# A change to a kernel

A Trainium2 kernel in raw Bass. Each change is traced through the code before it is run; then its result is given, and at the end why.

## The inputs

From the reference program:

~~~python
D_MODEL = 1024
BATCH = 1
SEQ = 512
DEPTH = 2
GRID_W = 64
CTX_LEN = 256
ROPE_BASE = 10000.0
Q_BLOCK = 128
EPS = 1e-6
MLA_HEADS = D_MODEL // 128
MLA_NOPE = 64
MLA_ROPE = 32
MLA_QK = MLA_NOPE + MLA_ROPE
MLA_V = 64
Q_LORA = 3 * D_MODEL // 8
KV_LORA = D_MODEL // 4
MLA_IN = Q_LORA + KV_LORA + MLA_ROPE
CONV_CH = D_MODEL // 2
CONV_K = 31
EVEN_IN = MLA_IN + 2 * CONV_CH
EVEN_OUT = MLA_HEADS * MLA_V + CONV_CH
RW_N = 64
RW_HEADS = D_MODEL // 128
RW_DIM = RW_HEADS * RW_N
DECAY_LORA = 64
ICLR_LORA = 64
GATE_LORA = 128
SHIFT_K = 3
RW_IN = 3 * RW_DIM + 2 * DECAY_LORA + 2 * ICLR_LORA + GATE_LORA
GN_EPS = 64e-5
NA_HEADS = D_MODEL // 128
NA_DIM = 64
WIN_H = 8
WIN_W = 16
NA_IN = 3 * NA_HEADS * NA_DIM
ODD_IN = RW_IN + NA_IN
ODD_OUT = RW_DIM + NA_HEADS * NA_DIM
N_EXPERTS = 16
D_EXPERT = D_MODEL
EC_FACTOR = 2
N_HEADS = 16
HEAD_DIM = D_MODEL // N_HEADS
HD = N_HEADS * HEAD_DIM
ROT_DIM = HEAD_DIM // 4
ROPE_THETA = 500000.0
N_KV_GROUPS = 2
CMP_LEN = 32
def setup_inputs(seed=0):
    out = dict(first_inputs(seed))
    for name, value in second_inputs(seed + 1).items():
        if name != "x":
            out[name + "_2"] = value
    return out
def setup_inputs(seed=0):
    import zlib
    import numpy as np
    out = dict(_drawn_inputs(seed))
    spreads = {}
    factors = {'norm1_g': 3.21,
     'mla_q_norm': 8.0,
     'mla_kv_norm': 7.194,
     'mla_q_g': 8.0,
     'mla_k_g': 8.0,
     'cv_dw_b': 5.405,
     'cv_ln_g': 4.174,
     'cv_ln_b': 8.0,
     'rw_w2': 4.635,
     'rw_k_k': 4.117,
     'rw_k_a': 3.308,
     'rw_r_k': 2.944,
     'rw_gn_g': 5.622,
     'rw_gn_b': 8.0,
     'na_q_g': 8.0,
     'na_k_g': 8.0,
     'na_rpb': 6.93,
     'a_norm_2': 4.938,
     'a_b_f_2': 2.942,
     'a_q_gain_2': 8.0,
     'a_k_gain_2': 7.623,
     'kv_norm_2': 8.0,
     'kc_pe_2': 8.0,
     'vc_pe_2': 63.198,
     'kc_gain_2': 8.0,
     'ks_gain_2': 8.0,
     'kw_gain_2': 8.0,
     'b_norm_2': 8.0,
     'b_b_gate_2': 49.39,
     'b_q_gain_2': 8.0,
     'f_norm_2': 2.744,
     'f_conv_b_2': 5.716}
    for name, (base, spread) in spreads.items():
        noise = np.random.default_rng([zlib.crc32(name.encode()), seed]).standard_normal(out[name].shape)
        drawn = base * np.exp(spread * noise) if base else spread * noise
        out[name] = __import__('jax').numpy.asarray(drawn.astype(out[name].dtype))
    for name, factor in factors.items():
        out[name] = (out[name] * factor).astype(out[name].dtype)
    return out
~~~

## The kernel

This version passes the check below. Parts that the changes do not touch are left out, as marked.

~~~python
from collections import namedtuple
from contextlib import ExitStack
import concourse.bass as bass
import numpy as np
from concourse import mybir
F32 = mybir.dt.float32
F32R = mybir.dt.float32r
I32 = mybir.dt.int32
ALU = mybir.AluOpType
ACT = mybir.ActivationFunctionType
AX_X = mybir.AxisListType.X
P = 128
D = 1024
KD = D // P
SEQ = 512
CTX = 256
LT = SEQ // P
CT = CTX // P
NT = LT + CT
TOK = SEQ + CTX
# ... lines 21 to 37 left out
    def sb(self, name, shape, dt=F32):
        return self.ctx.enter_context(self.nc.sbuf_tensor(f"{name}_{Stage.turn}", shape, dt))
    def ps(self, name, shape, dt=F32):
        return self.ctx.enter_context(self.nc.psum_tensor(f"{name}_{Stage.turn}", shape, dt))
    def sem(self, name):
        s = self.nc.alloc_semaphore(f"{name}_{Stage.turn}", num=self.next)
        self.next += 1
        self.sems.append(s)
        return s
# ... lines 47 to 53 left out
class Chain:
    def __init__(self, eng, sem):
        self.eng, self.sem, self.n = eng, sem, 0
    def __call__(self, ins):
        self.n += 1
        ins.then_inc(self.sem, 1)
        self.eng.wait_ge(self.sem, self.n)
def load_all(nc, pairs, ahead=(), ahead_landed=None, mod=None):
    with Stage(nc) as st:
        landed = st.sem("landed")
# ... lines 64 to 84 left out
        sums = st.sb("ada_sums", [P, 2, W])
        mod = st.sb("mod", [2, NCH * D])
        bias = st.sb("ada_bias", [2, NCH * D])
        ps = [st.ps(f"sums_ps{i}", [P, W]) for i in range(2)]
        pm = [st.ps(f"mod_ps{i}", [P, W]) for i in range(2)]
        pt = st.ps("modT_ps", [P, 2 * KD, 2])
        landed = [st.sem(f"ada_landed{i}") for i in range(NL)]
# ... lines 92 to 99 left out
        summed = st.sem("chunk_summed")
        kept = st.sem("chunk_kept")
# ... lines 102 to 185 left out
        self.landed = [nc.alloc_semaphore(f"{name}_landed{i}", num=Stage.LONG + 20 + low + i) for i in range(len(sources))]
# ... lines 187 to 191 left out
    def __init__(self, nc, ctx, mods, groups, before, sums=None, per=4):
        self.nc, self.before, self.mods, self.per = nc, before, mods, per
# ... lines 194 to 199 left out
        self.b, self.rows = mods["b"], mods["rows"]
        self.ring = ctx.enter_context(nc.sbuf_tensor(f"ada_ring_{before}", [P, 4, 2, 512], F32))
        self.part = ctx.enter_context(nc.sbuf_tensor(f"ada_part_{before}", [P, 512], F32))[:, :]
        self.sums = ctx.enter_context(nc.sbuf_tensor(f"ada_rows_{before}", [2, per, 512], F32))[:, :, :] \
            if sums is None else sums
        sems = mods["sems"]
        self.landed = sems[:4]
        self.bias_landed, self.used, self.sums_kept, self.summed, self.kept, self.stored = sems[4:]
# ... lines 208 to 227 left out
    def partial(self, pe, c, ps):
        pe_mm = self.nc.tensor.matmul
        done = self.before + c
        if done >= 2:
            pe.wait_ge(self.sums_kept, done - 1)
        acc = ps[c % 2]
        for g in range(4):
            pe.wait_ge(self.landed[g], 16 * (done + 1))
            for k in range(2):
                c0 = 32 * (g % 2 * 2 + k)
                mm = pe_mm(acc[c0:c0 + 32, :], self.padded[:, 2 * g + k, :], self.ring[:, g, k, :], start=g < 2, stop=g >= 2,
                           tile_position=(0, c0), skip_group_check=True)
            mm.then_inc(self.used, 1)
    def total(self, pe, c, ps):
        pe_mm = self.nc.tensor.matmul
        done = self.before + c
        if done >= 2:
            pe.wait_ge(self.kept, done - 1)
        pe.wait_ge(self.sums_kept, done + 1)
        pe.wait_ge(self.bias_landed, 16 * self.biases)
        r, out = self.slot(c), ps[2 + c % 2][0:2, :]
        pe_mm(out, self.select, self.part, start=True, stop=False)
        pe_mm(out, self.ident[r, r], self.sums[r, c % 4, :], start=False, stop=True).then_inc(self.summed, 1)
# ... lines 251 to 282 left out
    tiles = [t for s in segments for t in range(s[0], s[0] + s[1])]
# ... lines 284 to 290 left out
        rt = st.sb("root", [P, n])
        rs = st.sb("inverse_root", [P, n])
        ps = [st.ps(f"turn_ps{i}", [P, 512]) for i in range(4)]
        squared = st.sem("squared")
        mean_ready = st.sem("mean_ready")
        root_ready = st.sem("root_ready")
# ... lines 297 to 299 left out
        kept = st.sem("kept")
# ... lines 301 to 303 left out
        part = st.sb("low_unshifted", [P, 4, 512]) if shifted else None
        units = [(first, count, gain, shift, k) for first, count, gain, shift in segments for k in range(K)]
        mod_ps = [st.ps(f"ada_ps{i}", [P, 512]) for i in range(4 if mod is not None else 0)]
# ... lines 307 to 414 left out
    before = [sum(len(units(p)) for p in pieces[:c]) for c in range(len(pieces) + 1)]
# ... lines 416 to 418 left out
        ps = [st.ps(f"lin_ps{i}", [P, 512]) for i in range(NB)]
        landed = [st.sem(f"w_landed{i}") for i in range(RING)] if early is None else early.landed
# ... lines 421 to 426 left out
        summed = st.sem("summed")
        kept = st.sem("kept")
        chained = st.sem("chained")
# ... lines 430 to 535 left out
    tiles = sorted(column)
# ... lines 537 to 546 left out
    before = [sum(len(units(p)) for p in pieces[:c]) for c in range(len(pieces) + 1)]
# ... lines 548 to 551 left out
        part = st.sb("shifted", [P, 2, HK, P]) if shifted else None
        ss, rs, eps = st.sb("sum_squares", [P, nt]), st.sb("inverse_root", [P, nt]), st.sb("eps", [P, 1])
        shapes = [normed_heads[c][0].shape for c in order]
        wide = [P, max([z[1] for z in shapes], default=1), max([z[2] for z in shapes], default=1)]
        sq = st.sb("head_squares", wide + [HD]) if heads else None
        hs, hr = (st.sb(f"head_{n}", [P, 2] + wide[1:]) if heads else None for n in ("sums", "roots"))
# ... lines 558 to 560 left out
        ps = [st.ps(f"lin_ps{i}", [P, 512]) for i in range(NB)]
        tp = [st.ps(f"turn_ps{i}", [P, HK, P]) for i in range(4)]
        landed = [st.sem(f"w_landed{i}") for i in range(RING)] if early is None else early.landed
        beside_done = st.sem("beside_done")
        eps_ready, squared, root_ready = st.sem("eps_ready"), st.sem("squared"), st.sem("root_ready")
# ... lines 566 to 568 left out
        summed, kept, chained = st.sem("summed"), st.sem("kept"), st.sem("chained")
# ... lines 570 to 850 left out
    wh, wl, xn, row = bufs
    HK, NL, NC = KD // 2, 2, 4
    wv = w.rearrange("(g k p) n -> g p k n", p=P, k=HK)
    chunks = [(c0, g) for c0 in (0, 512) for g in range(2)]
    with Stage(nc) as st:
        land, landed = early.land, early.landed
        first, second = st.sb("first_squares", [P, LT]), st.sb("second_squares", [P, LT])
        rs, eps, table = st.sb("inverse_root", [P, LT]), st.sb("eps", [P, 1]), st.sb("root_table", [P, 1])
        ps = [[st.ps(f"out_ps{i}_{t}", [P, 512]) for t in range(LT)] for i in range(2)]
        hi_ready, split, used = st.sem("w_hi_ready"), st.sem("w_split"), st.sem("chunk_used")
        ffn_hi = st.sem("ffn_w_hi_ready")
        summed, kept = st.sem("rows_summed"), st.sem("rows_kept")
        squared, total, root_ready = st.sem("squared"), st.sem("squares_added"), st.sem("root_ready")
        eps_ready, row_landed = st.sem("eps_ready"), st.sem("gain_landed")
        normed, turned = st.sem("rows_normed"), st.sem("halves_turned")
        rows_hi, rows_lo = st.sem("halves_hi_ready"), st.sem("halves_lo_ready")
        chained = st.sem("chained")
# ... lines 868 to 1017 left out
def head_norm(nc, z, tiles, heads, dim, gain, pre=None, rope=None, scale=1.0, mod=None, pieces=()):
    n = len(tiles)
    with Stage(nc) as st:
        sq = st.sb("squares", [P, n, heads, dim])
        ss = st.sb("sum_squares", [P, n, heads])
        rt = st.sb("root", [P, n, heads])
        assembled = st.sem("assembled")
        squared = st.sem("squared")
        mean_ready = st.sem("mean_ready")
        root_ready = st.sem("root_ready")
        normed = st.sem("normed")
        gained = st.sem("gained")
        chained = st.sem("chained")
        mod_ps = [st.ps(f"ada_ps{i}", [P, 512]) for i in range(4 if mod is not None else 0)]
# ... lines 1032 to 1102 left out
        ps = [st.ps(f"turn_ps{i}", [P, 512]) for i in range(4)]
        turned = st.sem("turned")
        kept = st.sem("kept")
# ... lines 1106 to 1154 left out
        ps = [st.ps(f"stack_ps{i}", [P, 512]) for i in range(4)]
# ... lines 1156 to 1158 left out
        kept = st.sem("kept")
# ... lines 1160 to 1197 left out
def paired_attention(nc, groups, ident, early=None, spare=None, bias_landed=None, beside=None):
    units = [u for g in groups for u in g[1]]
# ... lines 1200 to 1206 left out
    chunks, first = [], []
# ... lines 1208 to 1215 left out
        ps = [st.ps(f"score_ps{i}", [P, BANKS, 512]) for i in range(NS)]
# ... lines 1217 to 1224 left out
        one = st.sb("one", [P, 1])
# ... lines 1226 to 1231 left out
        inv = st.sem("inverse_ready")
# ... lines 1233 to 1235 left out
        summed = st.sem("values_summed")
# ... lines 1237 to 1393 left out
        chained = st.sem("chained")
# ... lines 1395 to 1419 left out
    sums = [(c, sequences[i]) for c, i in parts]
# ... lines 1421 to 1436 left out
    sums = [(c, sequences[i]) for c, i in parts]
# ... lines 1438 to 1467 left out
        rt = st.sb("root", [P, NT])
        xn = st.sb("normed", [P, 3, W])
        rows = [st.ps(f"rows_ps{t}", [P, W]) for t in range(NT)]
# ... lines 1471 to 1474 left out
        root_ready = st.sem("root_ready")
        normed = st.sem("normed")
        back = st.sem("columns_turned")
        kept = st.sem("kept")
        chained = st.sem("chained")
# ... lines 1480 to 1932 left out
        def sb(name, shape, c=ctx):
            return c.enter_context(nc.sbuf_tensor(name, shape, F32))
# ... lines 1935 to 2055 left out
def wkv_direction(nc, back, LW, CC, AD, U, kk, V, YT, BS, S, em, etm, mid, spare, spare2, cst):
# ... lines 2057 to 2071 left out
    with Stage(nc) as st:
# ... lines 2073 to 2197 left out
        def _(dve):
# ... lines 2199 to 2221 left out
            def inverse_start(s):
# ... lines 2223 to 2228 left out
                for g in range(2):
                    dve.wait_ge(sm["gram_z"], 2 * s + g + 1)
                    chain(tt(Zb[g][:, :, :], b4(bz[g]), wide(lvT[:, 0, :]), ALU.mult))
                    tt(Zb[g][:, :, :], Zb[g][:, :, :], wide(eye), ALU.add).then_inc(sm["inv_start"], 1)
# ... lines 2233 to 2247 left out
            def output_rows(s):
                c0 = order[s]
                dve.wait_ge(sm["y_done"], lats[s] + 1)
                tt(sl(YT, c0), sl(YT, c0), yp, ALU.add).then_inc(sm["y_read"], 1)
            def masked(to, mask, sem, sem_kept, count):
                for g in range(2):
                    dve.wait_ge(sm[sem], count + g + 1)
                    tt(to[g][:, :, :], v4(m[g]), wide(mask), ALU.mult).then_inc(sm[sem_kept], 1)
# ... lines 2256 to 2264 left out
            for s in range(NCHUNK):
# ... lines 2266 to 2272 left out
                for n in range(LC):
                    i = 2 * LC * s + 2 * n
                    for g in range(2):
# ... lines 2276 to 2280 left out
                        if n < LC - 1:
                            tt(Zb[g][:, :, :], Zb[g][:, :, :], b4(bz[g]), ALU.add).then_inc(sm["z_kept"], 1)
                            tt(X[g][:, :, :], X[g][:, :, :], b4(bx[g]), ALU.add).then_inc(sm["x_kept"], 1)
# ... lines 2284 to 2299 left out
                for g in range(2):
                    tt(X[g][co, :, :], X[g][co, :, :], b4(bx[g])[co], ALU.add)
                    tt(Z[s % 2][g][co, :, co], Zb[g][co, :, :], b4(bz[g])[co], ALU.add).then_inc(sm["x_kept"], 1)
# ... lines 2303 to 2308 left out
        def _(pe):
# ... lines 2310 to 2314 left out
            def gram(banks, lhs, rh, sem):
                for h in range(8):
                    q, g = h // 2, h % 2
                    ins = mm(banks[g][:, q * P:(q + 1) * P], hd(lhs, h), hd(rh, h), start=True, stop=True,
                             skip_group_check=True)
# ... lines 2320 to 2331 left out
            def solve(s):
                if lat[s]:
                    output_before(s, 0)
                pe.wait_ge(sm["x_kept"], 2 * LC * (s + 1))
                pe.wait_ge(sm["z_full"], 2 * (s + 1))
                for h in range(8):
                    ins = mm(hv(m[0], h), Z[s % 2][h % 2][:, h // 2, :], hv(rhs, h), start=True, stop=True,
                             skip_group_check=True)
# ... lines 2340 to 2366 left out
            def side(s, n):
# ... lines 2368 to 2390 left out
                elif n == LV - 1:
# ... lines 2392 to 2395 left out
                    for j in range(4):
                        mm(m[0][:, j * P:(j + 1) * P], A[:, j, :], S0[s % 2][:, j, :], start=True, stop=False,
                           skip_group_check=True)
                        for h in (2 * j, 2 * j + 1):
                            ins = mm(hv(m[0], h), MT[h % 2][:, j, :], hv(V[:, c, :], h), start=False, stop=True,
                                     skip_group_check=True)
                    ins.then_inc(sm["rhs_done"], 1)
            def between(s):
                pe.wait_ge(sm["prod_kept"], 2 * LV * (s + 1))
                pe.wait_ge(sm["x_kept"], 2 * LC * (s + 1))
# ... lines 2406 to 2411 left out
            for s in range(NCHUNK):
# ... lines 2413 to 2415 left out
                if s:
                    pe.wait_ge(sm["x_kept"], 2 * LC * s)
# ... lines 2418 to 2424 left out
                for n in range(LC):
# ... lines 2426 to 2440 left out
                    for g in range(2):
                        pe.wait_ge(sm["prod_kept"], i + g + 1)
                        if n:
                            pe.wait_ge(sm["x_kept"], kept - 2 + g + 1)
                        for q in range(4):
                            cols = slice(q * B, (q + 1) * B)
                            for hb in half if n < LC - 1 else [co]:
                                mm(bx[g][hb, cols], Pm[g][hb, q, :], X[g][hb, q, :], start=True, stop=True,
                                   skip_group_check=True)
                            for hb in half:
                                ins = mm(bz[g][hb, cols], X[g][hb, q, :], Pm[g][hb, q, :], start=True, stop=True,
                                         skip_group_check=True)
# ... lines 2453 to 2464 left out
def decay_and_rate(nc, dr, T, LW, CC, AD, em, etm, mid, w2, a2, cst, mod):
    back = dr == 1
    p0 = 64 * dr
    with Stage(nc) as st:
# ... lines 2469 to 2472 left out
        summed = st.sem("summed")
        kept = st.sem("kept")
        sums = st.sem("sums_ready")
        chained = st.sem("chained")
        block = st.block()
        units = [(q, j, r) for q in range(2) for j in range(4) for r in ((0, SEQ), (SEQ, TOK))]
        chunks = range(2)
        mod_ps = [st.ps(f"ada_ps{i}", [P, 512]) for i in range(4)]
# ... lines 2481 to 2487 left out
        def _(pe):
            for u, (q, j, (a, b)) in enumerate(units):
                if u >= 4:
                    pe.wait_ge(kept, u - 3)
                nc.tensor.matmul(ps[u % 4][:, 0:b - a], (w2, a2)[q][p0:p0 + 64, j * P:(j + 1) * P],
                                 T[p0:p0 + 64, q, a:b], start=True, stop=True).then_inc(summed, 1)
# ... lines 2494 to 2500 left out
        def _(act):
            for u, (q, j, (a, b)) in enumerate(units):
                act.wait_ge(summed, u + 1)
                nc.scalar.activation((LW, AD)[q][:, j, a:b], ps[u % 4][:, 0:b - a], ACT.Sigmoid,
                                     bias=cst[("w0", "a0")[q]][:, dr, j:j + 1]).then_inc(kept, 1)
                if u == 5:
                    mod.keep_partial(act, 0, mod_ps)
                if u == 11:
                    mod.keep_partial(act, 1, mod_ps)
                    mod.keep_total(act, 0, mod_ps)
            mod.keep_total(act, 1, mod_ps)
# ... lines 2512 to 2515 left out
        def _(dve):
            chain = Chain(dve, chained)
# ... lines 2518 to 2521 left out
            for j in range(4):
                dve.wait_ge(kept, 2 * j + 2)
                chain(nc.vector.tensor_scalar(LW[:, j, :], LW[:, j, :], -DECAY, None, ALU.mult))
                chain(nc.vector.tensor_tensor_scan(CC[:, j, :], keepm[:, :], LW[:, j, :], 0.0, ALU.mult, ALU.add))
                if back:
                    nc.vector.tensor_copy(tot[:, j, :], by(CC)[:, j, :, RC - 1])
                    chain(nc.vector.tensor_tensor(LW2[:, :], LW[:, j, :], CC[:, j, :], ALU.subtract))
                    last = nc.vector.tensor_tensor(by(CC)[:, j], LW2[:, :].rearrange("p (c t) -> p c t", t=RC),
                                                   tot[:, j, :].unsqueeze(2).broadcast_to([P, NCHUNK, RC]), ALU.add)
                    chain(last)
            m, e = (RC // 2, 0) if back else (RC // 2 - 1, RC - 1)
# ... lines 2533 to 2605 stand in the diff
        eps_ready = st.sem("eps_ready")
        v_landed, g2_landed = st.sem("v_landed"), st.sem("g2_landed")
# ... lines 2608 to 2618 stand in the diff
            early.load_first(sp)
        @block.tensor
        def _(pe):
            ones = cst["pair_ones"]
            def spread(to, src, sem):
                nc.tensor.matmul(to, ones, src, start=True, stop=True).then_inc(sem, 1)
            for j in range(4):
                pe.wait_ge(rated, j + 1)
                spread(pa[j][:, :], inv[:, j, :], bonus_summed)
# ... lines 2628 to 2641 stand in the diff
                pool.wait_ge(bonus_ready, j + 1)
                nc.gpsimd.tensor_tensor(YT[:, j, :], YT[:, j, :], sq[:, j, :], ALU.add).then_inc(added, 1)
            pool.wait_ge(added, 4)
        @block.scalar
        def _(act):
            for j in range(4):
                nc.scalar.activation(inv[:, j, :], BS[:, j, :], ACT.Copy, scale=cst["r_k"][:, j:j + 1]).then_inc(rated, 1)
            for j in range(4):
# ... lines 2650 to 2662 stand in the diff
            nc.vector.memset(eps[:, :], GN_EPS).then_inc(eps_ready, 1)
            dve.wait_ge(v_landed, 16)
            for j in range(4):
                dve.wait_ge(bonus_summed, j + 1)
                tt(sq[:, j, :], pa[j][:, :], VT[:, j, :], ALU.mult).then_inc(bonus_ready, 1)
            for j in range(4):
# ... lines 2669 to 2683 stand in the diff
    RWI, NAD = 1920, 512
    tiles = list(range(NT))
    with ExitStack() as outer, ExitStack() as ctx:
        def sb(name, shape, c=ctx):
            return c.enter_context(nc.sbuf_tensor(name, shape, F32))
        catT = sb("mixedT_1", [P, KD, SEQ], outer)
        out_early = OutEarly(nc, "od_w_out", -6, d["od_w_out"])
        x_landed = nc.alloc_semaphore("x_and_gates_landed", num=Stage.LONG + 17)
        gm = sb("gm1_1", [P, 2, KD])
        with nc.sbuf_tensor("h1T_1", [P, KD, TOK], F32) as hT:
            pass
        hh = ctx.enter_context(nc.sbuf_tensor("h1T_hi_1", [P, KD, TOK], F32R))
        low_dram = nc.dram_tensor("h1T_low_1", (P, KD, TOK), F32R).ap()
        x_kept = nc.dram_tensor("x_kept", (P, LT, D), F32).ap()
        modulated_gains(nc, d["norm1_g"][:, 1, :], modT, 1, gm, plus=1.0)
        with ExitStack() as c1:
            VN = sb("na_v", [P, NT, NAD], c1)
            Q = x[:, LT:NT, :].rearrange("p t (u v) -> p (t u) v", v=NAD)
            K = catT[:, :, :].rearrange("p k t -> p (k t)")[:, 0:NT * NAD].rearrange("p (t v) -> p t v", v=NAD)
            def keep(buf):
                return lambda ps, chain, t, a, b: nc.vector.tensor_copy(buf[:, t, a:b], ps)
            with nc.sbuf_tensor("h1T_low_1a", [P, KD, TOK], F32R) as hl:
# ... lines 2706 to 2716 left out
            with ExitStack() as c2:
                bias = sb("na_bias", [P, H8, NDR, 64], c2)
# ... lines 2719 to 2733 left out
        U = sb("rk", [P, 8, TOK])
        T = sb("lora_in", [P, 3, TOK])
# ... lines 2736 to 2738 left out
        v_kept = nc.dram_tensor("v_kept", (P, 4, SEQ), F32).ap()
        odd_loads = [(b[...], d[n]) for n, b in masks.items()]
        VF = x[:, 0:LT, :].rearrange("p t d -> p (t d)")[:, 0:4 * TOK].rearrange("p (j t) -> p j t", j=4)
        with nc.sbuf_tensor("h1T_low_1b", [P, KD, TOK], F32R) as hl:
# ... lines 2743 to 2755 left out
            rg = [(0, SEQ), (SEQ, TOK)]
            linear(nc, (hh, hl), KD, d["od_w_in"],
                   [("feat", 0, 512, rg, shifted(U, 0, 0)), ("feat", 512, 512, rg, shifted(U, 4, 4)),
                    ("feat", 1024, 512, rg, shifted(VF, 0, 8)), ("feat", 1536, 384, rg, shifted(T, 0, 12))], RING=2,
                   low_from=low_dram, beside=odd_loads)
        kk, LW = hT[:, 0:4, :], hT[:, 4:8, :]
        BS = sb("bonus_rates", [P, 4, SEQ])
        with ExitStack() as c1:
            cst = cst | {n: b[...] for n, b in masks.items()}
            YT = x[:, LT:NT, :].rearrange("p t (u v) -> p (t u) v", v=SEQ)
            w2, a2 = (x[:, i // 2, i % 2 * 512:(i % 2 + 1) * 512] for i in (3, 4))
            with ExitStack() as c2:
# ... lines 2768 to 2774 stand in the diff
                def clear(chain):
                    nc.vector.memset(YT[:, :, :], 0.0)
                vector_steps(nc, clear)
                for dr in range(2):
                    vector_steps(nc, lambda chain: nc.vector.memset(S[:, :, :], 0.0))
                    with ExitStack() as c3:
                        mod = ahead(c3, [(1, 4 * D + D * dr)], 16 + 2 * dr, per=2)
                        decay_and_rate(nc, dr, T, LW, CC, AD, em, etm, mid, w2, a2, cst, mod)
                    wkv_direction(nc, dr == 1, LW, CC, AD, U, kk, V, YT, BS, S[:, :, :], em, etm, mid,
# ... lines 2784 to 2790 stand in the diff
                  (x_landed, 32))
        return gains
F_TILES = 2816 // P
NCMP = (SEQ - 32) // 16 + 1
def forget_sums(nc, F, b_f, negs):
    with Stage(nc) as st:
        fT = st.sb("fT", [H16, SEQ])
        ab = st.sb("abs", [H16, SEQ])
# ... lines 2799 to 2803 left out
        chained = st.sem("chained")
        block = st.block()
        @block.scalar
        def _(act):
            act.wait_ge(absed, 1)
            nc.scalar.activation(ex[:, :], ab[:, :], ACT.Exp, scale=-1.0).then_inc(exped, 1)
            act.wait_ge(exped, 1)
            nc.scalar.activation(ex[:, :], ex[:, :], ACT.Ln, bias=1.0).then_inc(logged, 1)
# ... lines 2812 to 2832 left out
def forgetting(nc, d, x, cst, arrived):
    ident = cst["ident"]
    tiles = list(range(LT))
    with ExitStack() as ctx:
        def sb(name, shape, c=ctx):
            return c.enter_context(nc.sbuf_tensor(name, shape, F32))
        def sbr(name, shape, c=ctx):
            return c.enter_context(nc.sbuf_tensor(name, shape, F32R))
# ... lines 2841 to 2844 left out
        with nc.sbuf_tensor("fa_out_hi", [P, KD, SEQ], F32R) as oh, nc.sbuf_tensor("fa_out_lo", [P, KD, SEQ], F32R) as ol:
            pass
        Q, K = (sb(n, [P, LT, D]) for n in ("fa_q", "fa_k"))
# ... lines 2848 to 2886 left out
def conv_ffn(nc, d, layer, x, cst, product, side=None, out=None):
# ... lines 2888 to 2892 left out
    with ExitStack() as ctx:
# ... lines 2894 to 2909 left out
        parts, w_out, out_early, bufs = product
# ... lines 2911 to 2926 left out
        chained = st.sem("chained")
        block = st.block()
        rows = (2, 3, 0, 1)
        @block.sync
        def _(sp):
# ... lines 2932 to 2935 left out
            if out is not None:
# ... lines 2937 to 2939 left out
                sp.wait_ge(row_stored, 16 * len(rows))
# ... lines 2941 to 3035 left out
class Positions:
    def __init__(self, nc, ctx, d):
        self.nc = nc
        n = LT + 1
        def sb(name, shape, dt=F32):
            return ctx.enter_context(nc.sbuf_tensor(name, shape, dt))
# ... lines 3042 to 3047 left out
        self.landed, self.ready, self.looked = (nc.alloc_semaphore(name, num=Stage.LONG + 42 + i)
# ... lines 3049 to 3060 left out
    def angles(self, dve, chain):
# ... lines 3062 to 3081 left out
        ts(A, A, lim, -lim, ALU.min, ALU.max).then_inc(self.ready, 1)
    def look_up(self, act):
        act.wait_ge(self.ready, 1)
# ... lines 3085 to 3091 left out
class Compress:
# ... lines 3093 to 3098 left out
    def enter(self, st, tp, roped):
# ... lines 3100 to 3112 left out
        (self.landed, self.ready, self.read, self.summed, self.gelued, self.turned, self.kept, self.rows, self.doubled, self.sturned,
         self.shi, self.skept, self.mean, self.root, self.normed) = (st.sem(n) for n in names)
# ... lines 3115 to 3121 left out
    def blocks(self, dve, kept, units):
        dve.wait_ge(kept, units)
# ... lines 3124 to 3184 left out
    def scalar(self, act):
# ... lines 3186 to 3190 left out
        act.wait_ge(self.summed, 1)
# ... lines 3192 to 3195 left out
        self.nc.scalar.activation(self.ss[:, :], self.ss[:, :], ACT.Sqrt).then_inc(self.root, 1)
        for i in range(2, 6):
            hi(i)
    def vector(self, dve, chain):
# ... lines 3200 to 3214 left out
        dve.wait_ge(self.rows, 1)
# ... lines 3216 to 3222 left out
        dve.wait_ge(self.root, 1)
# ... lines 3224 to 3234 left out
def compressed_attention(nc, qs, kch, kcl, ET, mask, gate, cst):
# ... lines 3236 to 3238 left out
    with Stage(nc) as st:
# ... lines 3240 to 3258 left out
        chained = st.sem("chained")
        block = st.block()
        @block.tensor
        def _(pe):
            pe.wait_ge(whole, 1)
            for q in range(4):
                for c in range(4):
                    mm = nc.tensor.matmul(ps[q][32 * c:32 * c + 32, :], kc[:, q // 2, :],
                                          qs[:, 4 * q + c, :].bitcast(F32), start=True, stop=True,
                                          tile_position=(0, 32 * c), skip_group_check=True)
# ... lines 3269 to 3304 left out
        def _(dve):
            chain = Chain(dve, chained)
            tt = nc.vector.tensor_tensor
            def subtracted(i):
                t = tiles[i]
                e, m = E[:, t, :, 0:blocks[t]], mx[:, t, :]
                wide = [P, H16, blocks[t]]
# ... lines 3312 to 3314 left out
                tt(e, e, m.unsqueeze(2).broadcast_to(wide), ALU.subtract).then_inc(sub, 1)
            def normalised(i):
                t = tiles[i]
                e, z = E[:, t, :, 0:blocks[t]], sm[:, t, :]
                wide = [P, H16, blocks[t]]
# ... lines 3320 to 3328 left out
                tt(e, e, z.unsqueeze(2).broadcast_to(wide), ALU.mult).then_inc(probs, 1)
# ... lines 3330 to 3339 left out
def branch_gates(nc, gt, bias, copies):
    with Stage(nc) as st:
# ... lines 3342 to 3350 left out
        def _(dve):
            nc.vector.tensor_tensor(gt, gt, bias.unsqueeze(1).broadcast_to(list(gt.shape)), ALU.add).then_inc(biased, 1)
            for dst, src in copies:
                nc.vector.tensor_copy(dst, src)
def sparse_attention(nc, d, x, cst, side):
    ident = cst["ident"]
    tiles = list(range(LT))
    with ExitStack() as ctx:
        def sb(name, shape, c=ctx):
            return c.enter_context(nc.sbuf_tensor(name, shape, F32))
# ... lines 3361 to 3371 left out
        with ExitStack() as c1:
# ... lines 3373 to 3376 left out
            w1, w2 = sb("cmp_w1", [P, 2, 16, 256], c1), sb("cmp_w2", [P, 2, 2, 64], c1)
            loads = [(w1[:, s], d[n + "_w1"].rearrange("(m p) h -> p m h", p=P)) for s, n in enumerate(("kc", "vc"))]
# ... lines 3379 to 3430 left out
def build(nc, d, out):
    with ExitStack() as ctx:
        def sb(name, shape, dt=F32):
            return ctx.enter_context(nc.sbuf_tensor(name, shape, dt))
# ... lines 3435 to 3438 left out
        wide = ["q_g", "k_g", "na_q_g", "na_k_g", "a_q_gain", "a_k_gain", "b_q_gain", "kc_gain", "ks_gain",
                "kw_gain"]
        cst |= {n: sb(n, [P, d[n].shape[0]]) for n in wide}
        loads = [(x[:, 0:LT, :], d["x"].rearrange("(t p) d -> p t d", p=P)),
# ... lines 3443 to 3449 left out
        mod_dram = [nc.dram_tensor(f"mod_rows_{i}", (2, 6 * D), F32).ap() for i in range(2)]
# ... lines 3451 to 3454 left out
        landed = [nc.alloc_semaphore(f"quarter_landed{c}", num=Stage.LONG + 56 + c) for c in range(16)]
        loaded = [0] * len(landed)
        names = Ahead.NAMES
        mods = {"stores": 0, "biases": 0, "padded": padded[:, :, :], "select": select4[:, :], "ident": cst["ident"],
                "w": [d["ada_w"][i] for i in range(2)], "b": [d["ada_b"][i] for i in range(2)], "rows": mod_dram,
                "sems": [nc.alloc_semaphore(f"ada_{n}", num=beyond + i) for i, n in enumerate(names)]}
# ... lines 3461 to 3464 left out
        with nc.sbuf_tensor("gates0", [P, 2, D], F32) as gates:
# ... lines 3466 to 3469 left out
        with nc.sbuf_tensor("gates1", [P, 1, D], F32) as gates:
# ... lines 3471 to 3478 left out
def host_inputs(a):
# ... lines 3480 to 3495 left out
    i = np.arange(P)
    o["causal"] = np.where(i[None, :] <= i[:, None], 0, NEG).astype(np.float32)
    t = np.arange(SEQ)
    inv = np.float32(10000.0) ** (-np.arange(0, 16, 2, dtype=np.float32) / np.float32(16))
    ar, ac = (t // 64).astype(np.float32)[:, None] * inv, (t % 64).astype(np.float32)[:, None] * inv
    ang = np.concatenate([ar, ar, ac, ac], -1).reshape(LT, P, 32).transpose(1, 0, 2)
    sign = np.tile(np.repeat(np.array([-1, 1], np.float32), 8), 2)
    o["rope_cos"], o["rope_sin"] = f(np.cos(ang)), f(np.sin(ang) * sign)
    o["od_w_in"], o["od_w_out"] = a["od_w_in"][0], a["od_w_out"][0]
    o["shift_w"] = f(a["rw_shift_w"][0].T.reshape(15, P, 3).transpose(1, 0, 2))
    for n in ("w0", "a0"):
        o[n] = f(a["rw_" + n][0].reshape(2, 4, P).transpose(2, 0, 1))
    for n in ("k_a", "k_k", "r_k", "gn_g", "gn_b"):
        o[n] = col(a["rw_" + n][0])
    for n in ("rw_w2", "rw_a2"):
        o[n] = a[n][0].reshape(P, RW)
    o["rw_g2"] = a["rw_g2"][0]
    o["na_q_g"], o["na_k_g"] = a["na_q_g"][0], a["na_k_g"][0]
    before = (i[:, None] < i[None, :]).astype(np.float32)
    o["strict"] = np.stack([before, before.T], 1)
    o["incl"] = np.stack([before + o["ident"], before.T + o["ident"]], 1)
    b = i[:P // 2]
    lv = np.stack([(b[:, None] // (2 * s) == b[None, :] // (2 * s)) & (b[:, None] // s > b[None, :] // s)
# ... lines 3519 to 3524 stand in the diff
    dcol = np.clip(kc[None, :] - qc[:, None] + 15, 0, 30)
    drow = dr[None, :] - (i // 64)[:, None]
    b = a["na_rpb"][0][:, drow[:, :, None], dcol[:, None, :]].transpose(1, 0, 2, 3)
    o["na_bias"] = np.where(inside[:, None, None, :], b, np.float32(NEG))
    for n in ("a_w_in", "a_w_out", "b_w_in", "b_w_out"):
        o[n] = a[n + "_2"][0]
    for n in ("kv_w", "kc_w1", "kc_w2", "vc_w1", "vc_w2", "kc_gain", "ks_gain", "kw_gain", "f_w_down"):
        o[n] = a[n + "_2"]
# ... lines 3533 to 3539 left out
    o["positions"] = np.asarray(a["positions_2"])[0]
    inv = np.float32(500000.0) ** (-np.arange(8, dtype=np.float32) * np.float32(2.0 / 16))
    o["inv_freq"] = np.concatenate([inv, inv]).astype(np.float32)
    o["sin_sign"] = np.repeat(np.array([-1, 1], np.float32), 8)
    pe = np.stack([a["kc_pe_2"], a["vc_pe_2"]])
    o["cmp_pe"] = pe.reshape(2, 16, 2, 64).transpose(2, 3, 0, 1).reshape(P, 2, 16)
    n, q = np.arange(32), np.arange(SEQ).reshape(LT, P).T
    o["cmp_mask"] = ((16 * n + 31 <= q[:, :, None]) & (n < NCMP)).astype(np.float32)
# ... lines 3548 to 3560 left out
~~~

## The check

Each version is built for the chip and then run in the instruction-level simulator with its race detector on. The run must end, and the outputs must be finite and agree with the reference within bounds. A version can fail by a data race, a semaphore race, a deadlock, NaN or inf, wrong values, a read of memory that it has not written, or a refusal by the build. The simulator fills memory that was never written with NaN and refuses most reads of bytes that still belong to an earlier tile. The race detector takes semaphore waits and drains, with what follows from them, as order. Queue order serves between TensorE's matmuls and transposes, except in the row-tile case below; on another engine it does not order a compute instruction's write after an earlier compute instruction's read, whatever the distance. It also counts as data races, when nothing orders them, two engines on one PSUM bank and 32-partition quadrant, reads included; two matmuls from different row tiles of one tiling mode into one bank and quadrant; and two Pool instructions in which different Q7 cores both read or both write the same 16 partitions, the cores being counted from each operand's start partition. A wait on an engine's compute instruction covers its earlier compute instructions. Most reads of SBUF or PSUM bytes last written under another tensor's name are refused, padding included.

## Change 1, to the kernel above

~~~diff
--- before.py
+++ after.py
@@ -2533,73 +2533,93 @@
             nc.vector.tensor_copy(mid[:, :, :], by(CC)[:, :, :, m])
             chain(nc.vector.tensor_tensor(tot[:, :, :], by(CC)[:, :, :, e], by(CC)[:, :, :, m], ALU.subtract))
             dve.sem_inc(sums, 1)
-def head_unit_keys(nc, U, kk, T, cst, mod, loads):
+def head_unit_keys(nc, U, kk, T, cst, mod, loads, maps_dram):
+    NC = TOK // 256
     with Stage(nc) as st:
         sq = st.sb("squares", [P, 4, TOK])
-        inv = st.sb("inverse_norm", [P, 4, TOK])
+        maps = st.sb("head_maps", [P, 4, 160])
+        inv = st.sb("inverse_norm", [32 * NC, 256])
+        eps = st.sb("eps", [P, 1])
         ps = [st.ps(f"norm_ps{i}", [P, 512]) for i in range(4)]
-        ready = st.sem("squares_ready")
-        summed = st.sem("summed")
-        kept = st.sem("kept")
-        root = st.sem("root_ready")
-        chained = st.sem("chained")
+        eps_ready = st.sem("eps_ready")
+        maps_landed = st.sem("maps_landed")
+        scaled, squared = st.sem("keys_scaled"), st.sem("keys_squared")
+        summed, root, inverted = st.sem("summed"), st.sem("root_ready"), st.sem("inverse_ready")
+        spread, kept = st.sem("inverse_spread"), st.sem("kept")
         landed = st.sem("landed")
         chunks = range(4)
         mod_ps = [st.ps(f"ada_ps{i}", [P, 512]) for i in range(4)]
         block = st.block()
+        units = [(j, r) for j in range(4) for r in ((0, SEQ), (SEQ, TOK))]
+        def home(u):
+            return ps[(u + 1) % 4]
         @block.sync
         def _(sp):
+            sp.dma_start(maps[:, :, :], maps_dram).then_inc(maps_landed, 16)
             for dst, src in loads:
                 sp.dma_start(dst, src).then_inc(landed, 16)
             mod.sync(sp, chunks)
             mod.store(sp, chunks)
             sp.wait_ge(mod.stored, 80)
             sp.wait_ge(landed, 16 * len(loads))
-        units = [(j, r) for j in range(4) for r in ((0, SEQ), (SEQ, TOK))]
         @block.vector
         def _(dve):
-            chain = Chain(dve, chained)
-            wide = [P, 4, TOK]
-            chain(nc.vector.tensor_tensor(kk[:, :, :], U[:, 4:8, :], cst["k_k"].unsqueeze(2).broadcast_to(wide),
-                                          ALU.mult))
-            nc.vector.tensor_tensor(sq[:, :, :], kk[:, :, :], kk[:, :, :], ALU.mult).then_inc(ready, 1)
+            nc.vector.memset(eps[:, :], 1e-12).then_inc(eps_ready, 1)
+            for j in range(4):
+                nc.vector.tensor_scalar(kk[:, j, :], U[:, 4 + j, :], cst["k_k"][:, j:j + 1], None, ALU.mult).then_inc(scaled, 1)
+            dve.wait_ge(root, 1)
+            nc.vector.reciprocal(inv[:, :], inv[:, :]).then_inc(inverted, 1)
             for u, (j, (a, b)) in enumerate(units):
-                dve.wait_ge(summed, u + 1)
-                nc.vector.tensor_scalar(inv[:, j, a:b], ps[u % 4][:, 0:b - a], 1e-12, None, ALU.add).then_inc(kept, 1)
-            dve.wait_ge(root, 1)
-            chain(nc.vector.reciprocal(inv[:, :, :], inv[:, :, :]))
-            chain(nc.vector.tensor_tensor(kk[:, :, :], kk[:, :, :], inv[:, :, :], ALU.mult))
+                dve.wait_ge(spread, u + 1)
+                nc.vector.tensor_tensor(kk[:, j, a:b], kk[:, j, a:b], home(u)[:, 0:b - a], ALU.mult).then_inc(kept, 1)
+            dve.wait_ge(kept, len(units))
         @block.tensor
         def _(pe):
             mod.partial(pe, 0, mod_ps)
-            pe.wait_ge(ready, 1)
+            pe.wait_ge(maps_landed, 16)
+            for j in range(4):
+                pe.wait_ge(squared, j + 1)
+                for c in range(NC):
+                    mm = nc.tensor.matmul(ps[0][32 * c:32 * c + 32, 0:256], maps[:, j, 0:32], sq[:, j, 256 * c:256 * c + 256],
+                                          start=j == 0, stop=j == 3, tile_position=(0, 32 * c), skip_group_check=True)
+            mm.then_inc(summed, 1)
+            mod.total(pe, 0, mod_ps)
+            mod.partial(pe, 1, mod_ps)
+            pe.wait_ge(inverted, 1)
             for u, (j, (a, b)) in enumerate(units):
                 if u >= 4:
                     pe.wait_ge(kept, u - 3)
-                nc.tensor.matmul(ps[u % 4][:, 0:b - a], cst["pair_ones"], sq[:, j, a:b], start=True, stop=True) \
-                    .then_inc(summed, 1)
-            mod.partial(pe, 1, mod_ps)
+                for c in range(a // 256, b // 256):
+                    mm = nc.tensor.matmul(home(u)[:, 256 * c - a:256 * c - a + 256], maps[32 * c:32 * c + 32, j, 32:160],
+                                          inv[32 * c:32 * c + 32, :], start=True, stop=True)
+                mm.then_inc(spread, 1)
             for c in chunks[2:]:
-                mod.total(pe, c - 2, mod_ps)
+                mod.total(pe, c - 1, mod_ps)
                 mod.partial(pe, c, mod_ps)
-            for c in chunks[2:]:
-                mod.total(pe, c, mod_ps)
+            mod.total(pe, 3, mod_ps)
         @block.scalar
         def _(act):
             nc.scalar.activation(T[:, 0, :], T[:, 0, :], ACT.Tanh)
             nc.scalar.activation(T[:, 2, :], T[:, 2, :], ACT.Sigmoid)
+            for j in range(4):
+                act.wait_ge(scaled, j + 1)
+                nc.scalar.activation(sq[:, j, :], kk[:, j, :], ACT.Square).then_inc(squared, 1)
             mod.keep_partial(act, 0, mod_ps)
-            act.wait_ge(kept, len(units))
-            nc.scalar.activation(inv[:, :, :], inv[:, :, :], ACT.Sqrt).then_inc(root, 1)
+            act.wait_ge(eps_ready, 1)
+            act.wait_ge(summed, 1)
+            nc.scalar.activation(inv[:, :], ps[0][0:32 * NC, 0:256], ACT.Sqrt, bias=eps[0:32 * NC, :]).then_inc(root, 1)
             for c in chunks[1:]:
                 mod.keep_total(act, c - 1, mod_ps)
                 mod.keep_partial(act, c, mod_ps)
             mod.keep_total(act, 3, mod_ps)
 GN_EPS = 64e-5
-def group_norm_gate(nc, YT, BS, VT, v_kept, T, g2, cst, catT, g2_dram, loads, landed, early):
+def group_norm_gate(nc, YT, BS, VT, v_kept, T, g2, cst, catT, g2_dram, loads, landed, early, maps_dram):
     with Stage(nc) as st:
         sq = st.sb("squares", [P, 4, SEQ])
         inv = st.sb("inverse_root", [P, 4, SEQ])
+        maps = st.sb("head_maps", [P, 4, 160])
+        rstd = st.sb("inverse_deviation", [64, 256])
+        maps_landed = st.sem("maps_landed")
         eps = st.sb("eps", [P, 1])
         pa = [st.ps(f"sums_ps{j}", [P, 512]) for j in range(4)]
         pm = [st.ps(f"mean_ps{j}", [P, 512]) for j in range(4)]
@@ -2608,11 +2628,12 @@
         rated, bonus_summed, bonus_ready, added = (st.sem(n) for n in ("rated", "bonus_summed", "bonus_ready", "bonus_added"))
         mean_summed, centred, squared = st.sem("mean_summed"), st.sem("centred"), st.sem("squared")
         var_summed, root, inverted, scaled = (st.sem(n) for n in ("var_summed", "root_ready", "inverse_ready", "scaled"))
-        gained, gate_summed = st.sem("gained"), st.sem("gate_summed")
+        spread_ready, gate_summed = st.sem("inverse_spread"), st.sem("gate_summed")
         block = st.block()
         @block.sync
         def _(sp):
             sp.dma_start(VT, v_kept).then_inc(v_landed, 16)
+            sp.dma_start(maps[:, :, :], maps_dram).then_inc(maps_landed, 16)
             sp.dma_start(g2, g2_dram).then_inc(g2_landed, 16)
             for dst, src in loads:
                 sp.dma_start(dst, src).then_inc(landed, 16)
@@ -2628,14 +2649,24 @@
             for j in range(4):
                 pe.wait_ge(added, j + 1)
                 spread(pm[j][:, :], YT[:, j, :], mean_summed)
+            pe.wait_ge(maps_landed, 16)
             for j in range(4):
                 pe.wait_ge(squared, j + 1)
-                spread(pa[j][:, :], sq[:, j, :], var_summed)
+                for c in range(2):
+                    mm = nc.tensor.matmul(pa[0][32 * c:32 * c + 32, 0:256], maps[:, j, 0:32], sq[:, j, 256 * c:256 * c + 256],
+                                          start=j == 0, stop=j == 3, tile_position=(0, 32 * c), skip_group_check=True)
+            mm.then_inc(var_summed, 1)
             pe.wait_ge(g2_landed, 16)
             for j in range(4):
                 pe.wait_ge(centred, j + 1)
                 nc.tensor.matmul(pm[j][:, :], g2[:, j * P:(j + 1) * P], T[:, 2, 0:SEQ], start=True, stop=True) \
                     .then_inc(gate_summed, 1)
+            pe.wait_ge(inverted, 1)
+            for j in range(4):
+                for c in range(2):
+                    mm = nc.tensor.matmul(pa[j][:, 256 * c:256 * c + 256], maps[32 * c:32 * c + 32, j, 32:160],
+                                          rstd[32 * c:32 * c + 32, :], start=True, stop=True)
+                mm.then_inc(spread_ready, 1)
         @block.gpsimd
         def _(pool):
             for j in range(4):
@@ -2650,13 +2681,8 @@
                 act.wait_ge(centred, j + 1)
                 nc.scalar.activation(sq[:, j, :], YT[:, j, :], ACT.Square).then_inc(squared, 1)
             act.wait_ge(eps_ready, 1)
-            for j in range(4):
-                act.wait_ge(var_summed, j + 1)
-                nc.scalar.activation(inv[:, j, :], pa[j][:, :], ACT.Sqrt, bias=eps[:, :], scale=1.0 / 64).then_inc(root, 1)
-            for j in range(4):
-                act.wait_ge(scaled, j + 1)
-                nc.scalar.activation(YT[:, j, :], YT[:, j, :], ACT.Identity, scale=cst["gn_g"][:, j:j + 1],
-                                     bias=cst["gn_b"][:, j:j + 1]).then_inc(gained, 1)
+            act.wait_ge(var_summed, 1)
+            nc.scalar.activation(rstd[:, :], pa[0][0:64, 0:256], ACT.Sqrt, bias=eps[0:64, :], scale=1.0 / 64).then_inc(root, 1)
         @block.vector
         def _(dve):
             tt = nc.vector.tensor_tensor
@@ -2669,15 +2695,21 @@
                 dve.wait_ge(mean_summed, j + 1)
                 nc.vector.scalar_tensor_tensor(out=YT[:, j, :], in0=pm[j][:, :], scalar=-1.0 / 64, in1=YT[:, j, :],
                                                op0=ALU.mult, op1=ALU.add).then_inc(centred, 1)
+            stt = nc.vector.scalar_tensor_tensor
+            dve.wait_ge(root, 1)
+            nc.vector.reciprocal(rstd[:, :], rstd[:, :]).then_inc(inverted, 1)
+            def out(j):
+                dve.wait_ge(scaled, j + 1)
+                dve.wait_ge(gate_summed, j + 1)
+                stt(out=catT[:, j, :], in0=YT[:, j, :], scalar=cst["gn_b"][:, j:j + 1], in1=pm[j][:, :],
+                    op0=ALU.add, op1=ALU.mult)
             for j in range(4):
-                dve.wait_ge(root, j + 1)
-                nc.vector.reciprocal(inv[:, j, :], inv[:, j, :]).then_inc(inverted, 1)
-                dve.wait_ge(inverted, j + 1)
-                tt(YT[:, j, :], YT[:, j, :], inv[:, j, :], ALU.mult).then_inc(scaled, 1)
-            for j in range(4):
-                dve.wait_ge(gained, j + 1)
-                dve.wait_ge(gate_summed, j + 1)
-                tt(catT[:, j, :], YT[:, j, :], pm[j][:, :], ALU.mult)
+                dve.wait_ge(spread_ready, j + 1)
+                stt(out=YT[:, j, :], in0=YT[:, j, :], scalar=cst["gn_g"][:, j:j + 1], in1=pa[j][:, :],
+                    op0=ALU.mult, op1=ALU.mult).then_inc(scaled, 1)
+                if j:
+                    out(j - 1)
+            out(3)
 NDR = 14
 def odd_layer(nc, d, x, modT, gates, cst, mod_dram, ahead, arrived):
     ident = cst["ident"]
@@ -2768,7 +2800,7 @@
                 mod = ahead(c2, [(1, 2 * D)], 12)
                 turn(nc, [([VF[:, j, t * P:(t + 1) * P] for j in range(4)], V[:, t, :], None) for t in tiles], ident,
                      beside=[(v_kept, VF[:, :, 0:SEQ])], early=mod)
-                head_unit_keys(nc, U, kk, T, cst, mod, [(w2, d["rw_w2"]), (a2, d["rw_a2"])])
+                head_unit_keys(nc, U, kk, T, cst, mod, [(w2, d["rw_w2"]), (a2, d["rw_a2"])], d["head_maps"])
             with ExitStack() as c2:
                 CC, AD = (sb(n, [P, 4, TOK], c2) for n in ("log_w_sum", "rate"))
                 em, etm, mid = (sb(n, [P, 4, NCHUNK], c2) for n in ("exp_mid", "exp_rest", "mid_sum"))
@@ -2784,7 +2816,7 @@
                                   catT[:, 0:4, :], x[:, 0:LT, :], cst)
             VT, g2 = sb("v_turned", [P, 4, SEQ], c1), sb("g2", [P, RW], c1)
             group_norm_gate(nc, YT, BS, VT[:, :, :], v_kept, T, g2[:, :], cst, catT, d["rw_g2"],
-                            [(x[:, 0:LT, :], x_kept), (gates[:, 0, :], mod_dram[0, 2 * D:3 * D].partition_broadcast(P))], x_landed, out_early)
+                            [(x[:, 0:LT, :], x_kept), (gates[:, 0, :], mod_dram[0, 2 * D:3 * D].partition_broadcast(P))], x_landed, out_early, d["head_maps"])
         ctx.close()
         gains = RowGains(nc, outer, d, 1, 1, mod_dram)
         add_gated(nc, catT, KD, d["od_w_out"], x, tiles[:LT], lambda t: gates[:, 0, :], gains.loads, gains.combine, out_early,
@@ -3519,6 +3551,9 @@
                    for s in (1 << n for n in range(LEVELS - 1))] + [b[:, None] == b[None, :]], 1).astype(np.float32)
     o["levels"] = np.tile(np.stack([lv, lv.transpose(2, 1, 0)], 1), (2, 1, 1, 1))
     o["pair_ones"] = (i[:, None] // 64 == i[None, :] // 64).astype(np.float32)
+    j, half = np.arange(4)[None, :, None], i // 64
+    o["head_maps"] = np.concatenate([i[None, None, :32] == 2 * j + half[:, None, None],
+                                     i[:, None, None] % 32 == 2 * j + half[None, None, :]], 2).astype(np.float32)
     qc, kc, dr = i % 64, np.arange(64), np.arange(1, NDR + 1)
     first = np.clip(qc - 8, 0, 48)
     inside = (kc[None, :] >= first[:, None]) & (kc[None, :] < first[:, None] + 16)
~~~

### Trace

**Step 1. Hunks in order.**
- `head_unit_keys`: takes `maps_dram`. `inv` shrinks from [P,4,TOK] to [96,256], since NC = 768/256 = 3. It adds `maps` [P,4,160] and `eps` [P,1], and semaphores for them.
- Its sync queue adds one DMA on `maps_landed`.
- Its vector work: four `tensor_scalar`, one small reciprocal, and eight products read from PSUM `home(u)`.
- Its tensor work: 12 column-tiled sums into `ps[0]`, `mod` calls in a new order, and spread matmuls into `ps[(u+1)%4]`.
- Its scalar work: four Square, then one Sqrt from `ps[0]`.
- `group_norm_gate`: adds `maps`, `rstd` [64,256] and `maps_landed`; `gained` becomes `spread_ready`. Variance goes to `pa[0]`, the spread to `pa[j]`. `gn_g` and `gn_b` move to the vector engine.
- `odd_layer`: both calls pass `d["head_maps"]`.
- `host_inputs`: builds `head_maps`.

**Step 2. Are the maps the right shape and content?** The first part compares `i[None, None, :32]` [1,1,32] with `2 * j + half[:, None, None]` [128,4,1], giving [128,4,32]. The second is `i[:, None, None] % 32` against [1,4,128], giving [128,4,128]. Joined they are [128,4,160]. Column 2j+half collects head 2j+half, and row 32c+2j+half sends it back. Rows 8 to 31 of a quadrant sum to 0. Sqrt(0 + 1e-12) is 1e-6, its reciprocal is 1e6, and the spread weight there is 0, so the product is finite and zero. The layout is right.

**Step 3. Sums in the key stage.** For j=0, c=0,1,2 the output is `ps[0][32 * c:32 * c + 32, 0:256]`, with K=128 and tile position (0, 32c). All three use the same rows of the array and separate quadrants. `start=j == 0` clears only its own quadrant, and j=1..3 accumulate there. The last matmul, j=3 c=2, carries `summed`. By queue order that covers all twelve. `sq[:, j, :]` is fully written by Square before `squared` reaches j+1. `maps` is guarded by `maps_landed` 16, with a single DMA on it.

**Step 4. Sqrt, reciprocal and the kk products.** The scalar engine waits `eps_ready` and `summed`, then reads partitions 0..95, all written. The vector engine waits `root`, inverts in place, and increments `inverted`. The products read `kk`, which the same engine wrote. Does anything order that pair? `scaled` goes to scalar, `squared` to tensor, `summed` to scalar and `root` to vector, so the write is complete. The scalar reads of `kk` lie on that same chain. Each product has one PSUM input and one SBUF input, which is legal.

**Step 5. Bank reuse.** Homes for u=0..7 are banks 1,2,3,0,1,2,3,0. At u=3, `ps[0]` was last read by the Sqrt, which precedes `inverted`. At u=4 the wait is `kept` ≥ 1, which frees bank 1. At u=7 it is `kept` ≥ 4, which frees bank 0. Reuse between units is ordered.

**Step 6. Can two matmuls within one unit collide?** The lines are:
`for c in range(a // 256, b // 256):`
`maps[32 * c:32 * c + 32, j, 32:160], inv[32 * c:32 * c + 32, :], start=True, stop=True`.
Take u=0, j=0, (a,b)=(0,512). c=0 has operands at partitions 0..31, so K=32, M=128 and row tile 0; it writes bank 1, partitions 0..127, columns 0..255. c=1 has operands at partitions 32..63, so it uses row tile 32, same K and M, and the same tiling mode. It writes bank 1, partitions 0..127, columns 256..511.

The columns are disjoint, but the bank and all four quadrants are the same. Is there a wait between them? The only wait in the loop, `pe.wait_ge(kept, u - 3)`, stands before the c loop and only for u ≥ 4. The increment on `spread` comes after the c loop. So nothing orders the pair except the queue. The Trainium skill's PSUM page says that two TensorE writes from different row tiles of one mode into one bank and quadrant raise the collision error, at disjoint or shared addresses alike, and that software has to synchronise them. The check states the same exception to queue order. This is a conflict on every schedule, for u = 0, 2, 4 and 6.

Could both land on the same row tile? No `tile_position` is given, but the tensor engine page ties the row position to the operands' start partition, 0 against 32, so they cannot. For u=1, (512,768), only c=2 runs, on row tile 64 alone in bank 2, and no partner exists within that unit.

**Step 7. Does a larger order rescue it?** The kernel's own `gram` sends h%2=0 and h%2=1 to separate `banks[g]`, and the `bx[g][hb, cols]` pairs keep separate partition halves. The new spread does neither.

**Step 8. `mod` order.** Tensor: partial 0, sums, total 0, partial 1, spreads, total 1, partial 2, total 2, partial 3, total 3. Scalar: keep_partial 0, Sqrt, keep_total 0, keep_partial 1, and so on alternately. `total(0)` waits `sums_kept` ≥ before+1, raised by keep_partial 0, which scalar reaches without `summed`. `partial(1)` waits `sums_kept` ≥ before, already met. keep_partial 1 needs partial 1, issued before `inverted` is awaited. Total 1 then finds its inputs. No cycle appears on printed lines; the bodies of `keep_partial` and `sync` are left out.

**Step 9. `group_norm_gate`.** The variance sums use column tiles 0 and 32 of `pa[0]` with K=128. `pa[0]` was drained by `bonus_ready` work, which precedes `added`, `mean_summed`, `centred` and `squared`. Sqrt reads [0:64, 0:256], fully written. The spread into `pa[j]` again has c=0 on row tile 0 and c=1 on row tile 32, writing columns 0..255 and 256..511 of one bank with no wait between. The same fault occurs for all four j.
`out(j)` waits `scaled` ≥ j+1 and `gate_summed` ≥ j+1, and computes (YT + gn_b) × gate after YT × gn_g × inverse deviation. The algebra matches the removed lines. `rated`, `centred` and `added` keep their waits; `gained` has no waiter left.

**Step 10. Space and names.** The key stage drops about 11 KiB of `inv` and gains 2.5 KiB of maps. The gate stage gains 3.5 KiB per partition; its total cannot be formed from the printed lines. The registration of `head_maps` among the inputs is left out, as is the semaphore limit of a stage.

**Step 11. Weighing.** Values, deadlock order and operand legality hold where printed. The spread matmuls of u=0, row tiles 0 and 32 into bank 1, are unordered on every schedule and are met first; the gate stage repeats the fault. The forecast is a data race reported on a PSUM bank in `head_unit_keys`. The remaining doubt is the unseen space and semaphore budget.

Verdict before the run: it fails with a data race (chance of passing: 4 in 100).

### Result

The version failed with a data race.

~~~text
PsumBankConflict: PSUM bank conflict (core 0): PE WRITE(norm_ps1_23) and the earlier PE WRITE(norm_ps1_23) both use PSUM bank 1, partitions 0-31, and nothing orders them: the earlier instruction is PE instruction #7444 and engine PE is only synchronized with PE instructions through #7433. PSUM collision: two Tensor Engine matmuls from different row tiles (stationary operands at SBUF partitions 0 and 32, tiling mode 32x128) write the same PSUM bank quadrant (partitions 0-127 and 0-127) without ordering. The PE array runs different row tiles of one tiling mode concurrently; on trn2 this is NRT error 1004 (PSUM_COLLISION) at 4 or more fp32 columns per matmul and silently wrong sums at 1-2 columns.
Prior Instruction I-14576 :  PE Matmult wait:S[inverse_ready_23]>=1 out=[dt.float32@norm_ps1_23_set:[[512, 128], [1, 256]]] in=[dt.float32@inverse_norm_23_set:[[256, 32], [1, 256]], dt.float32@head_maps_23_set+32:[[640, 32], [1, 128]]] start_tensor_calc=True stop_tensor_calc=True tile_size=(32, 128) tile_position=(0, 0) 
Current Instruction I-14577 :  PE Matmult out=[dt.float32@norm_ps1_23_set+256:[[512, 128], [1, 256]]] in=[dt.float32@inverse_norm_23_set+8192:[[256, 32], [1, 256]], dt.float32@head_maps_23_set+20512:[[640, 32], [1, 128]]] start_tensor_calc=True stop_tensor_calc=True tile_size=(32, 128) tile_position=(32, 0)  update:S[inverse_spread_23]++1
~~~

## Trying a fix

Step 6 found it: instructions 7444 and the next are u=0, c=0 and c=1, with `inv` rows from 0 and 32, both into `norm_ps1`. Step 9 names the same slip on `pa[j]`. One 256-column chunk per unit separates the banks; the gate stage, out of spare banks, gets a completion wait.

~~~diff
--- before.py
+++ after.py
@@ -2551,5 +2551,5 @@
         mod_ps = [st.ps(f"ada_ps{i}", [P, 512]) for i in range(4)]
         block = st.block()
-        units = [(j, r) for j in range(4) for r in ((0, SEQ), (SEQ, TOK))]
+        units = [(j, (256 * c, 256 * c + 256)) for j in range(4) for c in range(NC)]
         def home(u):
             return ps[(u + 1) % 4]
@@ -2665,7 +2665,8 @@
             for j in range(4):
                 for c in range(2):
-                    mm = nc.tensor.matmul(pa[j][:, 256 * c:256 * c + 256], maps[32 * c:32 * c + 32, j, 32:160],
-                                          rstd[32 * c:32 * c + 32, :], start=True, stop=True)
-                mm.then_inc(spread_ready, 1)
+                    if c:
+                        pe.wait_ge(spread_ready, 2 * j + 1)
+                    nc.tensor.matmul(pa[j][:, 256 * c:256 * c + 256], maps[32 * c:32 * c + 32, j, 32:160],
+                                     rstd[32 * c:32 * c + 32, :], start=True, stop=True).then_inc(spread_ready, 1)
         @block.gpsimd
         def _(pool):
@@ -2705,5 +2706,5 @@
                     op0=ALU.add, op1=ALU.mult)
             for j in range(4):
-                dve.wait_ge(spread_ready, j + 1)
+                dve.wait_ge(spread_ready, 2 * j + 2)
                 stt(out=YT[:, j, :], in0=YT[:, j, :], scalar=cst["gn_g"][:, j:j + 1], in1=pa[j][:, :],
                     op0=ALU.mult, op1=ALU.mult).then_inc(scaled, 1)
~~~

The key stage now has 12 units with one matmul each. Units u and u+4 share a bank, and `kept` at u-3 orders them; unit 3 takes bank 0 after `inverted`. In the gate stage the second half waits for the first, and the vector engine for both, with counts up to 8. No space is added. The remaining risk is a hidden fault in the gate stage, where a second `start` falls in a finished bank, or a tolerance. Chance of passing: 82 in 100.

The patched version passed the check.

The run confirms both mends together; nothing was run on a chip. The patch cures the fault: in `head_unit_keys` consecutive units use different banks, and in `group_norm_gate` each second half waits for the first to complete. It gives up the overlap of the two halves in one `pa[j]`, since both stay in that bank. No run tested the gate hunk alone, so a fault there before the patch is not proven by a message. The printed lines of the change show no third place.

## Why change 1 failed

The deciding rule is in the check's text and in the Trainium skill's PSUM page: queue order does not separate two matmuls from different row tiles of one tiling mode in one bank and quadrant. Before the change, each norm was spread by one matmul of `cst["pair_ones"]` with all 128 rows, so these matmuls had no smaller row tiles and queue order was enough between them.

The fault is one of the chip too, not only of the race detector. The skill page measured error 1004 at 4 or more fp32 columns per matmul, and these write 256. Not run on a chip here.

The trace in hindsight. The forecast was right, and step 6 decided it. The recounts of steps 3, 5 and 10 hold: twelve sums, homes 1,2,3,0,1,2,3,0, and 11 KiB less `inv` against 2.5 KiB of maps.

One attribution in step 6 is false: "at disjoint or shared addresses alike". The page says that of pairs of different engines; for two row tiles it names only one bank and quadrant. The message shows that disjoint columns count.

Step 9's second fault, in `pa[j]`, follows from the same rule but was not reached by the failing run; the patched version has a wait there. Steps 8 and 10 left doubts on omitted lines: the patched version keeps the `mod` order, the maps and `head_maps`, so these passed the check.

To carry over. When a change slices a matmul's stationary and moving operands at different 32-partition starts, list the bank and quadrant of each output. Two such row tiles of one tiling mode need different banks or quadrants, or a wait or an explicit drain between them, even for disjoint columns on one TensorE queue.
